# Modulated attention layer: latent and differential attention, gates, projections and layer norm

A Trainium2 kernel in Tile, and a series of changes to it. Each change is traced through the code, then its result is given.

The kernel runs in three phases, each with its own tile pools on SBUF and PSUM, and passes most intermediate results between them through DRAM scratch tiles. The first phase transposes and modulates blocks of tokens into `hts`, loads slices of `w_in` through `weights`, and projects them with TensorE as three products of high and low parts. Between pairs of projection tiles, `run` interleaves units of 256 tokens that `normed` normalises and `up` projects into keys, values and queries. The second phase computes both attentions with ScalarE, VectorE and DMA transposes, and the third applies gates, output projections, the residual and the layer norm. Order between engines comes from the tracked reads and writes of tiles, and a tile's slot is granted again only after its last reader.

## The inputs

The reference program's inputs, by name, type and shape:

~~~text
x: float32 [1, 2048, 1024]
c: float32 [1, 1024]
ctx: float32 [1, 256, 1024]
c_ctx: float32 [1024]
w_mod: float32 [1, 1024, 3072]
b_mod: float32 [1, 3072]
w_in: float32 [1, 1024, 5280]
mla_q_norm: float32 [1, 384]
mla_kv_norm: float32 [1, 256]
w_uq: float32 [1, 384, 768]
w_ukv: float32 [1, 256, 1024]
diff_lambda: float32 [1, 4, 64]
diff_subln: float32 [1, 128]
w_oa: float32 [1, 512, 1024]
w_ob: float32 [1, 512, 1024]
w_out: float32 [1, 1024, 1024]
ln_g: float32 [1, 1024]
ln_b: float32 [1, 1024]
~~~

## The kernel

This version passes the check below. Parts that the changes do not touch are left out, as marked.

~~~python
import math
from contextlib import ExitStack
import concourse.bass as bass
import concourse.tile as tile
from concourse import mybir
from concourse.masks import make_identity
from concourse._compat import with_exitstack
F32 = mybir.dt.float32
F32R = mybir.dt.float32r
F16 = mybir.dt.float16
I32 = mybir.dt.int32
AF = mybir.ActivationFunctionType
ALU = mybir.AluOpType
PSUM = bass.MemoryType.PSUM
DRAM = bass.MemoryType.DRAM
P = 128
D = 1024
NL = 2048
NC = 256
NT = NL + NC
KT = D // P
NKT = NT // P
H = 8
G = 4
LN_EPS = 1e-5
RMS_EPS = 1e-6
SUB_EPS = 1e-5
MLA_SCALE = 96.0 ** -0.5
DIFF_SCALE = 64.0 ** -0.5
LAM_INIT = 0.8 - 0.6 * math.exp(0.0)
ALPHA = 2.0 ** 0.25
PSC = 16384.0
LN_PSC = math.log(PSC)
VSC = 16384.0
WJ = 4
TBB = 1
STB = 3
BTB = 8
TPB = 4
FILL = (0.45, 0.6)
NG = 21
FK = 4
FO = 512
FB = 1
WZ0 = 1
WZT = 2
RB = 2
YR = 2
LOADC = 0.15
LEAD = 1
SPN = 3
ACC0 = 1.0
O_CQ, O_CKV, O_KR, O_GA, O_DQ, O_DK, O_DV, O_GD, O_MG = (
    0, 384, 640, 672, 1184, 1696, 2208, 2720, 3232)
MASK8 = [i ^ 8 for i in range(32)]
MASK16 = [i ^ 16 for i in range(32)]
@with_exitstack
def layer_kernel(ctx: ExitStack, tc: tile.TileContext, x, c, ctxt, c_ctx, w_mod, b_mod, w_in,
                 mla_q_norm, mla_kv_norm, w_uq, w_ukv, diff_lambda, diff_subln, w_oa, w_ob, w_out,
                 ln_g, ln_b, rope_m, rope_d, out):
    nc = tc.nc
    pe, dve, act, pool, sp = nc.tensor, nc.vector, nc.scalar, nc.gpsimd, nc.sync
    LQ = act
    x, ctxt = x[0], ctxt[0]
# ... lines 65 to 67 left out
    cp = ctx.enter_context(tc.tile_pool(name="consts", bufs=1))
    dr = ctx.enter_context(tc.tile_pool(name="scratch", bufs=1, space=DRAM))
    def dram(name, shape, dt):
        return dr.tile(shape, dt, tag=name, name=name)
# ... lines 72 to 87 left out
    ident = cp.tile([P, P], F32, tag="ident", name="ident")
    make_identity(nc, ident)
    ones = cp.tile([P, P], F32, tag="ones", name="ones")
    pool.memset(ones, 1.0)
    ones_r = cp.tile([P, P], F32R, tag="ones_r", name="ones_r")
    act.copy(ones_r, ones)
    def split(t32, hi, lo, eng_hi=act, eng_lo=dve):
        if eng_hi is act:
            act.copy(hi, t32)
        else:
            eng_hi.tensor_copy(hi, t32)
        eng_lo.tensor_tensor(lo, t32, hi.bitcast(F32) if hi.dtype == F32R else hi, op=ALU.subtract)
    def mm3(ps, w, m, first, last):
        (wh, wl), (mh, ml) = w, m
        pe.matmul(ps, wh, mh, start=first, stop=False)
        pe.matmul(ps, wh, ml, start=False, stop=False)
        pe.matmul(ps, wl, mh, start=False, stop=last)
    def rsqrt(tp, ms, n):
        r = tp.tile([P, 8], F32, tag="rs", name="rs_r", bufs=3)[:, :n]
        act.activation(r, ms, AF.Sqrt)
        dve.reciprocal(r, r)
        q = tp.tile([P, 8], F32, tag="rs", name="rs_q", bufs=3)[:, :n]
        dve.tensor_tensor(q, r, r, op=ALU.mult)
        dve.tensor_tensor(q, q, ms, op=ALU.mult)
        dve.tensor_scalar(q, q, -0.5, 1.5, op0=ALU.mult, op1=ALU.add)
        dve.tensor_tensor(q, q, r, op=ALU.mult)
        return q
    def row_rsqrt(tp, ps, s2, cnt, eps):
        parts = [tp.tile([P, 256], F32R, tag="t", name="s2p") for _ in range(2)]
        split(s2, parts[0], parts[1])
        for l in range(2):
            pe.matmul(ps, ones_r, parts[l], start=(l == 0), stop=(l == 1))
        ms, r, q = [tp.tile([P, 256], F32, tag="t", name=nm) for nm in ("ms", "rr", "rq")]
        dve.tensor_scalar(ms, ps, 1.0 / cnt, eps, op0=ALU.mult, op1=ALU.add)
        act.activation(r, ms, AF.Abs_reciprocal_sqrt)
        dve.tensor_tensor(q, r, r, op=ALU.mult)
        dve.scalar_tensor_tensor(q, q, -0.5, ms, op0=ALU.mult, op1=ALU.mult)
        dve.scalar_tensor_tensor(q, q, 1.5, r, op0=ALU.add, op1=ALU.mult)
        return q
    def rdma(o, i):
        return sp.dma_start(o.bitcast(F32) if o.dtype == F32R else o, i.bitcast(F32) if i.dtype == F32R else i)
    cols = cp.tile([P, 22], F32, tag="cols", name="cols")
    s1, shf = [[cp.tile([P, 2, 2], F32, tag=f"{nm}{jj}", name=f"{nm}{jj}") for jj in range(4)] for nm in ("s1", "shf")]
    sc = cp.tile([P, KT, 2], F32, tag="sc", name="sc")
    lamc = cp.tile([P, 4], F32, tag="lamc", name="lamc")
    subc = cp.tile([P, 1], F32, tag="subc", name="subc")
    vmax = cp.tile([P, 2, 36], F32, tag="vmax", name="vmax")
    pool.memset(vmax, 0.0)
    vsc = cp.tile([P, 4], F32, tag="vsc", name="vsc")
    zs = [cp.tile([P, 2, H + G], F32, tag=f"zs{u}", name=f"zs{u}") for u in range(8)]
    wi = w_in.rearrange("(j p) n -> p j n", p=P)
    with ExitStack() as st:
        ps_t = st.enter_context(tc.tile_pool(name="ppt", bufs=2, space=PSUM))
        ps_b = st.enter_context(tc.tile_pool(name="ppb", bufs=2, space=PSUM))
        ps_p = st.enter_context(tc.tile_pool(name="ppp", bufs=4, space=PSUM))
        hf_p = st.enter_context(tc.tile_pool(name="pxf", bufs=2, side="right"))
        xp = st.enter_context(tc.tile_pool(name="px", bufs=5, side="right"))
        rp = st.enter_context(tc.tile_pool(name="pwr", bufs=2, side="right"))
        wp = st.enter_context(tc.tile_pool(name="pww", bufs=2, side="right"))
        hp0 = st.enter_context(tc.tile_pool(name="ph0", bufs=1))
        mst = ExitStack()
        sp0 = mst.enter_context(tc.tile_pool(name="pm0", bufs=1))
        mp = mst.enter_context(tc.tile_pool(name="pm1", bufs=8))
        cc = sp0.tile([P, 2, KT], F32, tag="cc", name="cc")
        sp.dma_start(cc[:, 0, :], c[0].rearrange("(p j) -> p j", j=KT))
        sp.dma_start(cc[:, 1, :], c_ctx.rearrange("(p j) -> p j", j=KT))
        th = sp0.tile([P, 2, KT], F32, tag="th", name="th")
# ... lines 155 to 157 left out
        sc32 = sp0.tile([P, KT, 32], F32, tag="sc32", name="sc32")
        pool.memset(sc32, 0.0)
        dve.tensor_copy(sc32[:, :, 0:2], sc)
        rows = sp0.tile([22, P], F32, tag="rows", name="rows")
# ... lines 162 to 165 left out
        pr = ps_t.tile([P, 512], F32, tag="pt", name="pr")
# ... lines 167 to 169 left out
        lb = sp0.tile([P, 4, 64], F32, tag="lb", name="lb")
        act.dma_start(lb, diff_lambda[0].rearrange("a b -> (a b)").partition_broadcast(P))
        lpr = sp0.tile([P, 2, 64], F32, tag="lpr", name="lpr")
        dve.tensor_tensor(lpr, lb[:, 0:4:2, :], lb[:, 1:4:2, :], op=ALU.mult)
        lsum = sp0.tile([P, 2], F32, tag="lsum", name="lsum")
        dve.tensor_reduce(lsum, lpr, axis=mybir.AxisListType.X, op=ALU.add)
        lex = sp0.tile([P, 4], F32, tag="lex", name="lex")
# ... lines 177 to 184 left out
        sel = sp0.tile([P, 2], F32, tag="sel", name="sel")
        dve.tensor_reduce(sel, ident.rearrange("p (k r) -> p r k", r=32)[:, 0:2, :], axis=mybir.AxisListType.X, op=ALU.add)
        mrow = sp0.tile([P, 2048], F32, tag="mrow", name="mrow")
        def modulation(jj):
            pm = ps_b.tile([P, 512], F32, tag="pb", name="pm")
            for e in range(2):
                q = 4 * e + jj
                cs = slice(q * 256, (q + 1) * 256)
                wmt = mp.tile([P, KT, 256], F32, tag="wmt", name="wmt")
                sp.dma_start(wmt, wm[:, :, cs])
                pq = ps_p.tile([P, 512], F32, tag="pp", name="pq")
# ... lines 196 to 203 left out
            for e, dst in enumerate((shf[jj], s1[jj])):
                c0 = 8 * e + 2 * jj
                dve.tensor_tensor(dst, pmv[:, 2 * e:2 * e + 2, :], cols[:, c0:c0 + 2].unsqueeze(2).broadcast_to((P, 2, 2)), op=ALU.add)
            dve.tensor_scalar(s1[jj], s1[jj], 1.0, None, op0=ALU.add)
        hts = {}
        last_x = [None]
        def load_x(bi):
            src = x[(bi - 1) * 512:bi * 512, :] if bi > 0 else ctxt
            xt = []
            for r in range(4 if bi > 0 else 2):
                t = xp.tile([P, D], F32, tag="xt", name="xt")
                last_x[0] = sp.dma_start(t, src[r * P:(r + 1) * P, :]).ins
                xt.append(t)
            return xt
        def build_h(bi, xt, jj):
            lat = bi > 0
            i = 0 if lat else 1
            n = 512 if lat else 256
            slot = 0 if not lat else 1 + (bi - 1) % 2
            h = (hp if lat else hp0).tile([P, 2, 2, n], F32R, tag=f"hT{slot}_{jj}", name=f"hT{bi}_{jj}")
            for a in range(2):
                j = 2 * jj + a
                pt = ps_t.tile([P, 512], F32, tag="pt", name="pt")
                for r in range(n // P):
                    pe.transpose(pt[:, r * P:(r + 1) * P], xt[r][:, j * P:(j + 1) * P], ident)
                hf = hf_p.tile([P, 512], F32, tag="hf", name="hf")
                scale, shift = s1[jj][:, a, i:i + 1], shf[jj][:, a, i:i + 1]
                act.activation(h[:, 0, a, :], pt[:, :n], AF.Identity, bias=shift, scale=scale)
                dve.tensor_scalar(hf[:, :n], pt[:, :n], scale, shift, op0=ALU.mult, op1=ALU.add)
                (dve if a else pool).tensor_tensor(h[:, 1, a, :], hf[:, :n], h[:, 0, a, :].bitcast(F32), op=ALU.subtract)
            hts.setdefault(bi, []).append(h)
        def build_all(bi):
            xt = load_x(bi)
            for jj in range(4):
                build_h(bi, xt, jj)
        ready = {}
        def weights(c0, m):
            if c0 in ready:
                return ready.pop(c0)
            w, nj, mt = [], WJ * P // max(m, P), max(m, P)
            for j0 in range(0, KT, nj):
                raw = rp.tile([P, nj, mt], F32, tag="raw", name="raw", bufs=2 * KT // WJ)
                sp.dma_start(raw[:, :, :m], wi[:, j0:j0 + nj, c0:c0 + m])
                hl = [wp.tile([P, nj, mt], F32R, tag=f"w{i}", name=f"w{i}", bufs=2 * KT // WJ) for i in range(2)]
                split(raw[:, :, :m], hl[0][:, :, :m], hl[1][:, :, :m] if m >= P else hl[0][:, :, m:2 * m], eng_lo=pool)
                w += [[t[:, j, :] for t in hl] for j in range(nj)]
            return w
        xt0 = load_x(0)
        for jj in range(4):
            modulation(jj)
            build_h(0, xt0, jj)
        for t in range(2):
            c0 = O_CKV + t * P
            ready[c0] = weights(c0, P)
        mst.close()
        bw = st.enter_context(tc.tile_pool(name="bw", bufs=1))
        bt = st.enter_context(tc.tile_pool(name="bt", bufs=BTB))
        sq = st.enter_context(tc.tile_pool(name="pst", bufs=STB))
        tp = st.enter_context(tc.tile_pool(name="pt_", bufs=TPB))
        hp = st.enter_context(tc.tile_pool(name="ph", bufs=1))
        csp = st.enter_context(tc.tile_pool(name="pcs", bufs=2))
        def project(w, bi, m, sub):
            n = 512 if bi > 0 else 256
            pp = ps_p.tile([P, 512], F32, tag="pp", name="pp")
            for j in range(KT):
                h = hts[bi][j // 2][:, :, j % 2, :]
                first, last = j == 0, j == KT - 1
                if m == P:
                    mm3(pp[:, :n], w[j], (h[:, 0], h[:, 1]), first, last)
                elif m < P:
                    for l in ((0, 1) if first else (1, 0)):
                        pe.matmul(pp[:(2 - l) * m, :n], w[j][0][:, :(2 - l) * m], h[:, l],
                                  start=(first and l == 0), stop=(last and l == 0))
            if m > P:
                for r in range(2):
                    ts = slice((2 * sub + r) * P, (2 * sub + r + 1) * P)
                    for j in range(KT):
                        h = hts[bi][j // 2][:, :, j % 2, ts]
                        mm3(pp[:, r * m:(r + 1) * m], (h[:, 0], h[:, 1]), w[j], j == 0, j == KT - 1)
                n = 256
            return pp, n, (256 + (bi - 1) * 512 if bi > 0 else 0) + sub * 256, (bi - 1) * 512
        def roped(tpool, pp, m, n, mask, tb):
            sh = tpool.tile([P, n], F32, tag="t", name="sh")
            qa = tpool.tile([P, n], F32, tag="t", name="qa")
            dve.stream_shuffle(sh[:m], pp[:m, :n], mask)
            dve.tensor_tensor(qa[:m], pp[:m, :n], tb[:m, 0, :], op=ALU.mult)
            pool.tensor_tensor(sh[:m], sh[:m], tb[:m, 1, :], op=ALU.mult)
            dve.tensor_tensor(qa[:m], qa[:m], sh[:m], op=ALU.add)
            return qa
        def paired(tiles, blocks):
            while tiles:
# ... lines 295 to 297 left out
                for bi in blocks:
                    if bi not in hts:
                        build_all(bi)
                    for (c0, m, done), w in zip(pair, ws):
                        if bi > 0 or not (c0 < O_CKV or O_DQ <= c0 < O_DK):
                            for sub in range(2 if m > P and bi > 0 else 1):
                                done(bi, *project(w, bi, m, sub))
                yield
        def tiles_c():
            def done(dst, k_side):
                def f(bi, pp, n, k0, i0):
                    o = csp.tile([P, 512], F32, tag="o", name="o")
                    act.copy(o[:, :n], pp[:, :n])
                    c0 = k0 if k_side else i0
                    sp.dma_start(dst[:, c0:c0 + n], o[:, :n])
                return f
            return ([(O_CKV + t * P, P, done(ckv_s[t], True)) for t in range(2)] +
                    [(O_CQ + t * P, P, done(cq_s[t], False)) for t in range(3)])
        def tiles_qk(blocks):
            b0 = max(blocks[0], 1)
            td = sq.tile([P, 2, 1024], F32, tag="td", name="td", bufs=1)
            sp.dma_start(td, rope_d[:, :, (b0 - 1) * 512:(b0 + 1) * 512])
            def done(t):
                m = P if t >= 0 else 32
                def f(bi, pp, n, k0, i0):
                    s = sq.tile([P, 2, 512], F32R, tag="st", name="st")
                    src = pp
                    if t < 0:
                        src = tp.tile([P, n], F32, tag="t", name="krl")
                        act.copy(src[:m], pp[m:2 * m, :n])
                        dve.tensor_tensor(src[:m], src[:m], pp[:m, :n], op=ALU.add)
                    if bi > 0:
                        if t >= 0:
                            tb = td[:, :, (bi - b0) * 512:(bi - b0 + 1) * 512]
                        else:
                            tb = sq.tile([32, 2, 512], F32, tag="st", name="tbk")
                            sp.dma_start(tb, rope_m[0:32, :, i0:i0 + 512])
                        src = roped(tp, src, m, 512, MASK16 if t >= 0 else MASK8, tb)
                    split(src[:m, :n], s[:m, 0, :n], s[:m, 1, :n])
                    if t < 0:
                        rdma(kr_s[:, :, k0:k0 + n], s[:m, :, :n])
                        return
                    for a in range(2):
                        sa = s[a * 64:(a + 1) * 64, :, :n]
                        if t < 4:
                            rdma(dk_s[t][:, :, a, k0:k0 + n].rearrange("l d n -> d l n"), sa)
                        else:
                            rdma(dq_s[t - 4][:, a, :, i0:i0 + n], sa)
                return f
            return ([(O_KR, 32, done(-1))] + [(O_DK + t * P, P, done(t)) for t in range(4)] +
                    [(O_DQ + t * P, P, done(4 + t)) for t in range(4)])
        def abs_max(kind, col, pp):
            dve.tensor_reduce(vmax[:, kind, col:col + 1], pp, axis=mybir.AxisListType.X, op=ALU.max,
                              apply_absolute_value=True)
        def tiles_v():
            def done(t):
                def f(bi, pp, n, k0, i0):
                    abs_max(1, t // 2 * 9 + k0 // 256, pp)
                    o = csp.tile([P, 512], F32, tag="o", name="ov")
                    act.copy(o, pp)
                    for r in range(2):
                        sp.dma_start(vd_s[:, t:t + 2, k0 // P + r, :], o[:, r * 256:(r + 1) * 256].rearrange("p (t d) -> p t d", d=P))
                return f
            return [(O_DV + t * P, 2 * P, done(t)) for t in (0, 2)]
        def tiles_gates():
            def done(t):
                def f(bi, pp, n, k0, i0):
                    o = csp.tile([P, 512], F32, tag="o", name="o")
                    act.activation(o, pp, AF.Tanh, scale=0.5)
                    if t < 8:
                        dve.scalar_tensor_tensor(o, o, 1.0, pp, op0=ALU.add, op1=ALU.mult)
                    sp.dma_start(gt_s[:, t, i0:i0 + 512], o)
                return f
            return [(O_GA + t * P if t < 4 else O_GD + (t - 4) * P, P, done(t)) for t in range(24)]
        wuq = [bw.tile([P, 3, 768], F32R, tag=f"wuq{i}", name=f"wuq{i}") for i in range(2)]
        wkv = [bw.tile([P, 2, 1024], F32R, tag=f"wkv{i}", name=f"wkv{i}") for i in range(2)]
        def up_weights():
            for k in range(2):
                raw = xp.tile([P, D], F32, tag="xt", name="rawk")
                src = w_ukv[k * P:(k + 1) * P, :].rearrange("p (h d) -> p h d", h=H)
                sp.dma_start(raw[:, :512].rearrange("p (h d) -> p h d", h=H), src[:, :, 0:64])
                sp.dma_start(raw[:, 512:].rearrange("p (h d) -> p h d", h=H), src[:, :, 64:128])
                split(raw, wkv[0][:, k, :], wkv[1][:, k, :], eng_lo=pool)
            for k in range(3):
                raw = xp.tile([P, D], F32, tag="xt", name="rawq")
                src = w_uq[k * P:(k + 1) * P, :].rearrange("p (h d) -> p h d", h=H)
                sp.dma_start(raw[:, :512].rearrange("p (h d) -> p h d", h=H), src[:, :, 0:64])
                sp.dma_start(raw[:, 512:768].rearrange("p (h d) -> p h d", h=H), src[:, :, 64:96])
                split(raw[:, :768], wuq[0][:, k, :], wuq[1][:, k, :], eng_lo=pool)
        def normed(ui):
            lat = ui > 0
            k0, i0 = ui * 256, (ui - 1) * 256
            cn = []
            for lo_k, hi_k, src, c0 in ((3, 5, ckv_s, k0), (0, 3, cq_s, i0)):
                if lo_k == 0 and not lat:
                    continue
                nk = hi_k - lo_k
                cf = [bt.tile([P, 256], F32, tag="t", name="cf") for _ in range(nk)]
                s2 = []
                for k in range(nk):
                    sp.dma_start(cf[k], src[k][:, c0:c0 + 256])
                    s2.append(bt.tile([P, 256], F32, tag="t", name="s2"))
# ... lines 400 to 402 left out
                pr = ps_t.tile([P, 512], F32, tag="pt", name="prow")
                r = row_rsqrt(bt, pr[:, :256], s2[0], P * nk, RMS_EPS)
                ck = []
                for k in range(nk):
                    if k % 2 == 0:
                        cp2 = xp.tile([P, 2, 2, 256], F32R, tag="xt", name="cn")
# ... lines 409 to 414 left out
        def up(ui, cn):
            lat = ui > 0
            k0, i0 = ui * 256, (ui - 1) * 256
            def two(wt, nk, ck, c0):
                pb = ps_b.tile([P, 2, 256], F32, tag="pb", name="pb")
                for a in range(2):
                    for k in range(nk):
                        cs = slice(c0 + a * P, c0 + (a + 1) * P)
                        mm3(pb[:, a, :], (wt[0][:, k, cs], wt[1][:, k, cs]), (ck[k][:, 0, :], ck[k][:, 1, :]),
                            k == 0, k == nk - 1)
                return pb
            for tt in range(2):
                pb = two(wkv, 2, cn[0], tt * 256)
                s = sq.tile([P, 2, 2, 256], F32R, tag="st", name="kst")
# ... lines 429 to 431 left out
            for a in range(2):
                pb = ps_b.tile([P, 512], F32, tag="pb", name="pbv")
# ... lines 434 to 437 left out
                o = csp.tile([P, 512], F32, tag="o", name="vo")
# ... lines 439 to 442 left out
            tb = bt.tile([P, 2, 256], F32, tag="tb", name="tb", bufs=TBB)
            sp.dma_start(tb, rope_m[:, :, i0:i0 + 256])
            for tt in range(3):
                pb = two(wuq, 3, cn[1], tt * 256)
                s = sq.tile([P, 2, 2, 256], F32R, tag="st", name="qst")
# ... lines 448 to 456 left out
        def value_scale(kind):
            vm = bt.tile([P, 256], F32, tag="t", name="vm")
            dve.tensor_reduce(vm[:, 0:1], vmax[:, kind, :], axis=mybir.AxisListType.X, op=ALU.max)
            pvm = ps_t.tile([1, 512], F32, tag="pt", name="pvm")
            pe.transpose(pvm[:, :P], vm[:, 0:1], ident)
            vrow = bt.tile([1, 256], F32, tag="t", name="vrow")
            dve.tensor_reduce(vrow[:, 0:1], pvm[:, :P], axis=mybir.AxisListType.X, op=ALU.max)
            dve.tensor_scalar(vrow[:, 0:1], vrow[:, 0:1], 1e-30, 1.0 / VSC, op0=ALU.max, op1=ALU.mult)
            dve.tensor_copy(vrow[:, 1:2], vrow[:, 0:1])
            pvb = ps_t.tile([P, 512], F32, tag="pt", name="pvb")
            pe.matmul(pvb[:, 0:2], ones[0:1, :], vrow[:, 0:2], start=True, stop=True)
            act.copy(vsc[:, 2 + kind:3 + kind], pvb[:, 0:1])
            dve.reciprocal(vsc[:, kind:kind + 1], vsc[:, 2 + kind:3 + kind])
        def residual_gate():
            for hf in range(2):
                ga = tp.tile([P, 512], F32, tag="t", name="ga")
                for q in range(4):
                    wmt = xp.tile([P, KT, P], F32, tag="xt", name="wmg")
                    sp.dma_start(wmt, wm[:, :, 2048 + (4 * hf + q) * P:2048 + (4 * hf + q + 1) * P])
                    gq = ga[:, q * P:(q + 1) * P]
                    for j in range(KT):
                        if j == 0:
                            dve.tensor_scalar(gq, wmt[:, j, :], sc[:, j, 0:1], None, op0=ALU.mult)
                        else:
                            dve.scalar_tensor_tensor(gq, wmt[:, j, :], sc[:, j, 0:1], gq, op0=ALU.mult, op1=ALU.add)
                pg = ps_t.tile([1, 512], F32, tag="pt", name="pg")
                pe.matmul(pg, ones[:, 0:1], ga, start=True, stop=True)
                grow = bt.tile([1, 512], F32, tag="tb", name="grow", bufs=TBB)
                sp.dma_start(grow, b_mod[2048 + hf * 512:2560 + hf * 512].rearrange("(o n) -> o n", o=1))
                dve.tensor_tensor(grow, pg, grow, op=ALU.add)
                dve.tensor_scalar(grow, grow, 0.25, None, op0=ALU.mult)
                sp.dma_start(gr_s[:, hf * 512:(hf + 1) * 512], grow)
        def run(tiles, blocks, ups=()):
            ups = list(ups)
            cn = normed(ups[0]) if ups else None
            for _ in paired(tiles, blocks):
                if ups:
                    nx = normed(ups[1]) if len(ups) > 1 else None
                    up(ups.pop(0), cn)
                    cn = nx
        run(tiles_c(), (0, 1, 2))
        up_weights()
        run(tiles_qk((0, 1, 2)), (0, 1, 2), range(5))
        run(tiles_v(), (0, 1, 2))
        residual_gate()
        run(tiles_gates(), (1, 2))
        run(tiles_c(), (3, 4))
        for bi, jj in ((b, j) for b in (3, 4) for j in range(4)):
            with tc.issue_after(last_x[0]):
                rdma(hT_s[bi - 3][:, :, 2 * jj:2 * jj + 2, :], hts[bi][jj])
        qk = tiles_qk((3, 4))
        run(tiles_v(), (3, 4), range(5, 7))
        run(qk[:4], (3, 4), range(7, 9))
        value_scale(1)
        run(qk[4:] + tiles_gates()[NG:], (3, 4))
        value_scale(0)
    with ExitStack() as st:
        kp, qp_, vp = {}, {}, {}
        kp[1] = st.enter_context(tc.tile_pool(name="ck1", bufs=3))
        qp_[1] = st.enter_context(tc.tile_pool(name="cq1", bufs=1))
        vr = st.enter_context(tc.tile_pool(name="cvr", bufs=2))
        vp[1] = st.enter_context(tc.tile_pool(name="cv1", bufs=1))
        kp[0] = st.enter_context(tc.tile_pool(name="ck0", bufs=3))
        qp_[0] = st.enter_context(tc.tile_pool(name="cq0", bufs=2))
        spool = st.enter_context(tc.tile_pool(name="cs", bufs=5))
        sm = st.enter_context(tc.tile_pool(name="csm", bufs=12))
        vp[0] = st.enter_context(tc.tile_pool(name="cv0", bufs=1))
        op_ = st.enter_context(tc.tile_pool(name="co", bufs=1))
        ptp = st.enter_context(tc.tile_pool(name="cpt", bufs=4))
        p16 = st.enter_context(tc.tile_pool(name="c16", bufs=4))
        fh = st.enter_context(tc.tile_pool(name="fh", bufs=4, side="right"))
        fr = st.enter_context(tc.tile_pool(name="fr", bufs=FB, side="right"))
        fw = st.enter_context(tc.tile_pool(name="fw", bufs=FB, side="right"))
        fo = st.enter_context(tc.tile_pool(name="fo", bufs=1, side="right"))
        ps_s = st.enter_context(tc.tile_pool(name="cps", bufs=3, space=PSUM))
        ps_f = st.enter_context(tc.tile_pool(name="cpf", bufs=1, space=PSUM))
        ps_o = st.enter_context(tc.tile_pool(name="cpo", bufs=1, space=PSUM))
        lq = [sp]
        def ldma(o, i):
            lq[0].dma_start(o.bitcast(F32) if o.dtype == F32R else o, i.bitcast(F32) if i.dtype == F32R else i)
        def gate_weights(t, j0):
            c0 = O_GA + t * P if t < 4 else O_GD + (t - 4) * P
            w = [fw.tile([P, FK, P], F32R, tag=f"w{i}", name=f"fw{i}") for i in range(2)]
            raw = fr.tile([P, FK, P], F32, tag="raw", name="fraw")
            lq[0].dma_start(raw, wi[:, j0:j0 + FK, c0:c0 + P])
            split(raw, w[0], w[1], eng_lo=pool)
            return w
        def gate_units():
            ws = []
            for b in range(2, 4):
                hs = []
                for jj in range(4):
                    h = fh.tile([P, 2, 2, 512], F32R, tag="h", name="fhT")
# ... lines 550 to 558 left out
                for t in range(NG):
                    pp = ps_f.tile([P, 512], F32, tag="pf", name="pf")
# ... lines 561 to 569 left out
                    for c0 in range(0, 512, FO):
                        o = fo.tile([P, FO], F32, tag="fo", name="fo")
# ... lines 572 to 580 left out
        def after(ins):
            return tc.issue_after(ins) if ins is not None else ExitStack()
        def fill(n):
            acc[0] += n
            while acc[0] >= 1.0:
                with after(mark[0]), tc.high_priority(offset=-2000):
                    acc[0] -= next(filler, 1.0)
        def softmax_tile(qk, ks, scale, shift, zsum):
            s = spool.tile([P, NT], F32, tag="s", name="s")
            z = sm.tile([P, 4], F32, tag="z", name="z")
            for g in range(3):
                ps = ps_s.tile([P, 1024], F32, tag="ps", name="ps")
# ... lines 593 to 610 left out
        def new_pts():
            return [ptp.tile([P, 2, 9, 2, P], F16, tag="pt", name="pt") for _ in range(2)]
        def transposed(pts, i, s, shared):
            for e in range(2):
                hl = p16.tile([P, 2, 1152], F16, tag="hl", name="hl")
                se = s[:, e * 1152:(e + 1) * 1152]
                act.copy(hl[:, 0], se)
                (dve if shared and e else pool).tensor_tensor(hl[:, 1], se, hl[:, 0], op=ALU.subtract)
                sp.dma_start_transpose(pts[e][:, :, :, i, :].rearrange("p l k q -> p (l k) q"),
                                       hl.rearrange("p l n -> p (l n)"))
        def pt_part(pts, kt, l):
            return pts[kt // 9][:, l, kt % 9].rearrange("p i q -> p (i q)")
        def av_end(po, dst):
            o = op_.tile([P, 256], F32, tag="o", name="o")
            dve.tensor_copy(o, po)
            LQ.dma_start(dst, o)
        def diff_av(pts, vv, dst, parts):
            po = ps_o.tile([P, 256], F32, tag="po", name="po")
            for kt in range(NKT):
                for i, (w, l) in enumerate(((0, 0), (0, 1), (1, 0))):
                    pe.matmul(po, vv[:, w, kt, :], pt_part(pts, kt, l), start=(kt == 0 and i == 0),
                              stop=(kt == NKT - 1 and i == 2))
                if (kt + 1) * parts % NKT < parts and kt < NKT - 1:
                    yield
            av_end(po, dst)
        def mla_av(pts, vv, dst):
            po = ps_o.tile([P, 256], F32, tag="po", name="po")
            def high(kts):
                for kt in kts:
                    pe.matmul(po, vv[:, kt, :], pt_part(pts, kt, 0), start=(kt == 0), stop=(kt == NKT - 1))
            def low(kts):
                for kt in kts:
                    c0 = kt % 2 * 64
                    pe.matmul(po[c0:c0 + 64], vv[:, kt, 0:64], pt_part(pts, kt, 1), start=False, stop=False)
# ... lines 645 to 650 left out
        def load_q(kind, h, u):
            q0 = u * 256
            if kind == 0:
                qt = qp_[0].tile([P, 2, 256], F32R, tag="q0", name="q0")
                ldma(qt[0:64], qn_s[h // 2][(h % 2) * 64:(h % 2) * 64 + 64, :, q0:q0 + 256])
                ldma(qt[64:96], qr_s[h // 4][(h % 4) * 32:(h % 4) * 32 + 32, :, q0:q0 + 256])
            else:
                qt = qp_[1].tile([P, 2, 2, 256], F32R, tag="q1", name="q1")
                for e in range(2):
                    ldma(qt[e * 64:(e + 1) * 64], dq_s[h][:, :, :, q0:q0 + 256])
            return qt
        def mla_soft(h, u, qt, ks, pts):
            for i in range(2):
                qs = qt[0:96, :, i * P:(i + 1) * P]
                k_hi, k_lo = (lambda k: k[0:96, 0, :]), (lambda k: k[0:96, 1, :])
                s = softmax_tile([(qs[:, 0, :], k_hi), (qs[:, 0, :], k_lo), (qs[:, 1, :], k_hi)], ks, MLA_SCALE, LN_PSC,
                                 zs[u][:, i, h:h + 1])
                transposed(pts, i, s, n_ >= len(units) - 2)
                yield
        def diff_soft(h, u, qt, ks, pts):
            for i in range(2):
                def scores(m, shift, zsum):
                    qs = qt[:, m, :, i * P:(i + 1) * P]
                    km = (lambda k: k[:, m, :])
                    return softmax_tile([(qs[:, 0, :], km), (qs[:, 1, :], km)], ks, DIFF_SCALE, shift, zsum)
# ... lines 676 to 678 left out
                w = sm.tile([P, 3], F32, tag="w", name="w")
# ... lines 680 to 685 left out
        def load_k(kind, h):
            ks = []
            for g in range(3):
                k = kp[kind].tile([P, 2, 768], F32R, tag=f"k{kind}", name=f"k{kind}")
                cs = slice(g * 768, (g + 1) * 768)
                if kind == 0:
                    ldma(k[0:64], kn_s[h // 2][(h % 2) * 64:(h % 2) * 64 + 64, :, cs])
                    ldma(k[64:96], kr_s[:, :, cs])
                else:
                    ldma(k, dk_s[h][:, :, :, cs].rearrange("l d m n -> (l d) m n"))
                ks.append(k)
            return ks
        def load_v(kind, h):
            sv = vsc[:, kind:kind + 1]
            if kind == 0:
                vt = vp[0].tile([P, NKT, P], F16, tag="va", name="va")
                hi, lo = vt[:, :, 0:64], vt[:, :, 64:128]
                src = va_s[:, h // 2, :, (h % 2) * 64:(h % 2) * 64 + 64]
            else:
                vt = vp[1].tile([P, 2, NKT, P], F16, tag="vd", name="vd")
# ... lines 706 to 708 left out
            for t in range(0, NKT, nt):
                raw = vr.tile([P, nt, 64 * (1 + kind)], F32, tag="vr", name="vraw")
# ... lines 711 to 719 left out
        LAG = 4
        PRE = 0
# ... lines 722 to 749 left out
                def job(parts, kind=kind, h=h, u=u, pts=pts):
                    c0 = u * 256
                    if u == 0:
                        vs_[kind] = load_v(kind, h)
                    vv = vs_[kind]
                    if kind == 0:
                        return mla_av(pts, vv, oa_s[h][u].rearrange("l d q -> (l d) q"))
                    return diff_av(pts, vv, od_s[:, h, c0:c0 + 256], parts)
# ... lines 758 to 760 left out
    with ExitStack() as st:
        def pool_(es, name, bufs, side=None):
            return es.enter_context(tc.tile_pool(name=name, bufs=bufs, side=side))
# ... lines 764 to 768 left out
        ps_z0 = st.enter_context(tc.tile_pool(name="e2p0", bufs=1, space=PSUM))
        def split_row(name, src, k, cs, p, raws, gate=None):
            w = [p.tile([P, cs.stop - cs.start], F32R, tag=f"{name}{i}", name=f"{name}{i}") for i in range(2)]
            for c0 in range(cs.start, cs.stop, 512):
                raw = raws[0].tile([P, 512], F32, tag=raws[1], name="rawe")
                sp.dma_start(raw, src[k * P:(k + 1) * P, c0:c0 + 512])
                if gate is not None:
                    pool.tensor_tensor(raw, raw, gate[:, c0:c0 + 512], op=ALU.mult)
                split(raw, *(t[:, c0 - cs.start:c0 - cs.start + 512] for t in w))
            return w
        with ExitStack() as s1_:
# ... lines 780 to 783 left out
            ps_y = s1_.enter_context(tc.tile_pool(name="e1p", bufs=4, space=PSUM))
            ps_r = s1_.enter_context(tc.tile_pool(name="e1pr", bufs=1, space=PSUM))
            def gated(b):
                cs = slice(b * 256, (b + 1) * 256)
                od = ip.tile([P, G, 256], F32, tag="od", name="od", bufs=1)
                rdma(od, od_s[:, :, cs])
                gt = ip.tile([P, KT, 256], F32, tag="g", name="g", bufs=1)
                rdma(gt, gt_s[:, 0:KT, cs])
                pss = ps_r.tile([P, 512], F32, tag="r", name="pss")
                for i in range(8):
                    if i % 4 == 0:
                        s2 = ip.tile([P, 2, 256], F32, tag="s2", name="s2", bufs=1)
                        act.activation(s2, od[:, i // 2:i // 2 + 2, :], AF.Square)
                    pe.matmul(pss[:, i:i + 1], s2[:, i // 2 % 2, (i % 2) * P:(i % 2 + 1) * P], ones[:, 0:1], start=True, stop=True)
                rz = tp.tile([P, 2, H + G], F32, tag="rz", name="rz", bufs=2)
# ... lines 799 to 801 left out
                cd = tp.tile([P, 8], F32, tag="cd", name="cd", bufs=2)
                dve.tensor_copy(cd.rearrange("p (g i) -> p i g", i=2), rz[:, :, H:])
                ms = tp.tile([P, 8], F32, tag="ms", name="ms", bufs=1)
# ... lines 805 to 810 left out
                for k in range(KT):
                    if k % 2 == 0:
                        pr = ps_r.tile([P, 2, 256], F32, tag="r", name="prow")
                        if k < 4:
                            zx = tp.tile([P, 2, 4, 64], F32, tag="zx", name="zx", bufs=1)
# ... lines 816 to 821 left out
                    uf = tp.tile([P, 256], F32, tag="t", name="uf")
                    if k < 4:
                        ab = ip.tile([P, 2, 256], F32, tag="ab", name="ab")
# ... lines 825 to 832 left out
                    u = ups[b % 2].tile([P, 2, 256], F32R, tag="u", name="u")
# ... lines 834 to 836 left out
            def wo_half(hf):
                return [split_row(f"wo{hf}{k}", w_oa if k < 4 else w_ob, k % 4, slice(hf * 512, (hf + 1) * 512), wpb if hf else wpa[k >= 6],
                                  (ups[hf], "u")) for k in range(KT)]
# ... lines 840 to 842 left out
            for b in range(8):
                cs = slice(b * 256, (b + 1) * 256)
                us, nxt = nxt, (gated(b + 1) if b < 7 else None)
                if b == WZ0:
                    gb = wzp.tile([P, D], F32, tag="gb", name="gb")
                    rdma(gb, gr_s[0].partition_broadcast(P))
                    wz = []
                for t in range(KT):
                    mg = gp.tile([P, 2, 256], F32, tag="mg", name="mg")
# ... lines 852 to 855 left out
                    py = ps_y.tile([P, 2, 256], F32, tag="py", name="py")
# ... lines 857 to 862 left out
                    y = gp.tile([P, 256], F32, tag="y", name="y")
                    pool.tensor_tensor(y, mg[:, 0, :], mg[:, 1, :], op=ALU.add)
                    rdma(y_s[b][:, t, :], y)
        yp = st.enter_context(tc.tile_pool(name="e2y", bufs=3))
        yr = st.enter_context(tc.tile_pool(name="e2r", bufs=YR))
        xp = st.enter_context(tc.tile_pool(name="e2x", bufs=3))
        cb = st.enter_context(tc.tile_pool(name="e2c", bufs=1))
        sm = st.enter_context(tc.tile_pool(name="e2s", bufs=4))
        zp = st.enter_context(tc.tile_pool(name="e2z", bufs=3))
        ps_z = st.enter_context(tc.tile_pool(name="e2p", bufs=3, space=PSUM))
        bc = cb.tile([P, 2, D], F32, tag="bc", name="bc")
        sp.dma_start(bc[:, 0, :], ln_g[0].partition_broadcast(P))
        sp.dma_start(bc[:, 1, :], ln_b[0].partition_broadcast(P))
        NTT = NL // P
        for t in range(NTT):
            y = ip.tile([P, 2, KT, P], F32R, tag="g", name="yt0", bufs=1) if t == 0 else \
                yp.tile([P, 2, KT, P], F32R, tag="y", name="yt")
            raw = ip.tile([P, KT, P], F32, tag="ab", name="yr0") if t == 0 else yr.tile([P, KT, P], F32, tag="yr", name="yr")
            sp.dma_start(raw, y_s[t // 2][:, :, t % 2 * P:(t % 2 + 1) * P])
            split(raw, y[:, 0], y[:, 1])
            xt = ip.tile([P, D], F32, tag="od", name="xt0", bufs=1) if t == 0 else xp.tile([P, D], F32, tag="x", name="xt")
            sp.dma_start(xt, x[t * P:(t + 1) * P, :])
            pz = (ps_z if t % 4 else ps_z0).tile([P, 2, 512], F32, tag="pz", name="pz")
            z = zp.tile([P, D], F32, tag="z", name="z")
            bs = sm.tile([P, 2, 6], F32, tag="bs", name="bs")
# ... lines 888 to 899 left out
            mv = sm.tile([P, 2], F32, tag="mv", name="mv")
            dve.bn_aggr(mv, bs)
            ve = sm.tile([P, 1], F32, tag="ve", name="ve")
# ... lines 903 to 911 left out
_INS = ['x', 'c', 'ctx', 'c_ctx', 'w_mod', 'b_mod', 'w_in', 'mla_q_norm', 'mla_kv_norm', 'w_uq', 'w_ukv',
        'diff_lambda', 'diff_subln', 'w_oa', 'w_ob', 'w_out', 'ln_g', 'ln_b']
_OUTS = [((1, NL, D), 'float32')]
# ... lines 915 to 918 left out
    def table(dim):
        half = dim // 2
        nf = half // 2
        inv = (np.float32(10000.0) ** (-np.arange(nf, dtype=np.float32) / np.float32(nf))).astype(np.float32)
        res = np.zeros((P, 2, NL), np.float32)
        for p in range(P):
            d = p % dim
            ang = (pos[d // half] * inv[d % nf]).astype(np.float32).astype(np.float64)
            res[p, 0] = np.cos(ang)
            res[p, 1] = np.sin(ang) * (-1.0 if d % half < nf else 1.0)
        return res
    return table(32), table(64)
def kernel(**inputs):
# ... lines 932 to 939 left out
    for name, a in given:
        a = _np.ascontiguousarray(a)
        arrays[f"in_{name}_dram"] = a
        args.append(nc.dram_tensor(f"in_{name}_dram", a.shape, _mybir.dt.from_np(a.dtype), kind="ExternalInput").ap())
    for i, (shape, dtype) in enumerate(_OUTS):
        dt = _mybir.dt.from_np(_np.dtype(dtype))
        args.append(nc.dram_tensor(f"out_{i}_dram", shape, dt, kind="ExternalOutput").ap())
# ... lines 947 to 951 left out
~~~

## The check

Each version is built for the chip and then run in the instruction-level simulator with its race detector on. The run must end, and the outputs must be finite and agree with the reference within bounds. A version can fail by a data race (a PSUM bank conflict among them), a semaphore race, a deadlock, NaN or inf, wrong values, a read of memory that it has not written, or a refusal by the build. The simulator fills memory that was never written with NaN and refuses most reads of bytes that still belong to an earlier tile. Tile gives a tile its slot at its first write; tiles of one tag take their slots in the order in which the code first writes them, while other ready work may be reordered; a deadlock over slots is found when the kernel is built.

## Change 1, to the kernel above

~~~diff
--- before.py
+++ after.py
@@ -496,8 +496,8 @@
                     cn = nx
         run(tiles_c(), (0, 1, 2))
         up_weights()
-        run(tiles_qk((0, 1, 2)), (0, 1, 2), range(5))
-        run(tiles_v(), (0, 1, 2))
+        run(tiles_qk((0, 1, 2)), (0, 1, 2), range(4))
+        run(tiles_v(), (0, 1, 2), (4,))
         residual_gate()
         run(tiles_gates(), (1, 2))
         run(tiles_c(), (3, 4))
~~~

The fifth up-projection unit moves from the run over tiles_qk to the following run over tiles_v, both for blocks 0, 1 and 2. Two things are to be checked: whether paired yields often enough in each run for units 0 to 4 each to pass through up once, and whether the xt and t slots taken by normed for unit 4 can be granted in their new code order.

`run` pops one unit at each yield in `up(ups.pop(0), cn)`. The kernel above passes with `range(5)` over the nine tiles of `tiles_qk` and `range(5, 7)` over the two of `tiles_v`, and no other line serves those units, so these lists yield at least five times and twice. The yield stands outside `for bi in blocks`. Four units and one unit therefore each pass through `up` once. Unit 4 reads `ckv_s` columns 1024:1280 and `cq_s` columns 768:1024, which `tiles_c` wrote for block 2.

`normed(4)` takes three `cn` tiles of tag xt, and px has five slots. It now follows `up(3)` in code, which holds the last reads of unit 3's tiles. Blocks 0 to 2 are already in `hts`, so no `load_x` intervenes, and `up(4)` precedes the first `wmg`.

For tag t, three `cf`, three `s2` and two `s2p` make eight, which is `BTB`. `ms`, `rr` and `rq` can take the three slots that `split` of `s2[0]` and the two `ones_r` matmuls return. Every wait points to earlier code.

Verdict: it passes the check.

Result: the version passed the check.

## Change 2, on top of change 1

~~~diff
--- before.py
+++ after.py
@@ -34,6 +34,7 @@
 VSC = 16384.0
 WJ = 4
 TBB = 1
+RWB = 3
 STB = 3
 BTB = 8
 TPB = 4
@@ -270,18 +271,10 @@
                 first, last = j == 0, j == KT - 1
                 if m == P:
                     mm3(pp[:, :n], w[j], (h[:, 0], h[:, 1]), first, last)
-                elif m < P:
-                    for l in ((0, 1) if first else (1, 0)):
-                        pe.matmul(pp[:(2 - l) * m, :n], w[j][0][:, :(2 - l) * m], h[:, l],
-                                  start=(first and l == 0), stop=(last and l == 0))
-            if m > P:
-                for r in range(2):
-                    ts = slice((2 * sub + r) * P, (2 * sub + r + 1) * P)
-                    for j in range(KT):
-                        h = hts[bi][j // 2][:, :, j % 2, ts]
-                        mm3(pp[:, r * m:(r + 1) * m], (h[:, 0], h[:, 1]), w[j], j == 0, j == KT - 1)
-                n = 256
-            return pp, n, (256 + (bi - 1) * 512 if bi > 0 else 0) + sub * 256, (bi - 1) * 512
+                else:
+                    ts = slice(sub * P, (sub + 1) * P)
+                    mm3(pp[:, :m], (h[:, 0, ts], h[:, 1, ts]), w[j], first, last)
+            return pp, n, (256 + (bi - 1) * 512 if bi > 0 else 0) + sub * P, (bi - 1) * 512
         def roped(tpool, pp, m, n, mask, tb):
             sh = tpool.tile([P, n], F32, tag="t", name="sh")
             qa = tpool.tile([P, n], F32, tag="t", name="qa")
@@ -300,7 +293,7 @@
                         build_all(bi)
                     for (c0, m, done), w in zip(pair, ws):
                         if bi > 0 or not (c0 < O_CKV or O_DQ <= c0 < O_DK):
-                            for sub in range(2 if m > P and bi > 0 else 1):
+                            for sub in range(1 if m == P else 4 if bi > 0 else 2):
                                 done(bi, *project(w, bi, m, sub))
                 yield
         def tiles_c():
@@ -318,25 +311,12 @@
             td = sq.tile([P, 2, 1024], F32, tag="td", name="td", bufs=1)
             sp.dma_start(td, rope_d[:, :, (b0 - 1) * 512:(b0 + 1) * 512])
             def done(t):
-                m = P if t >= 0 else 32
                 def f(bi, pp, n, k0, i0):
                     s = sq.tile([P, 2, 512], F32R, tag="st", name="st")
                     src = pp
-                    if t < 0:
-                        src = tp.tile([P, n], F32, tag="t", name="krl")
-                        act.copy(src[:m], pp[m:2 * m, :n])
-                        dve.tensor_tensor(src[:m], src[:m], pp[:m, :n], op=ALU.add)
                     if bi > 0:
-                        if t >= 0:
-                            tb = td[:, :, (bi - b0) * 512:(bi - b0 + 1) * 512]
-                        else:
-                            tb = sq.tile([32, 2, 512], F32, tag="st", name="tbk")
-                            sp.dma_start(tb, rope_m[0:32, :, i0:i0 + 512])
-                        src = roped(tp, src, m, 512, MASK16 if t >= 0 else MASK8, tb)
-                    split(src[:m, :n], s[:m, 0, :n], s[:m, 1, :n])
-                    if t < 0:
-                        rdma(kr_s[:, :, k0:k0 + n], s[:m, :, :n])
-                        return
+                        src = roped(tp, pp, P, 512, MASK16, td[:, :, (bi - b0) * 512:(bi - b0 + 1) * 512])
+                    split(src[:, :n], s[:, 0, :n], s[:, 1, :n])
                     for a in range(2):
                         sa = s[a * 64:(a + 1) * 64, :, :n]
                         if t < 4:
@@ -344,7 +324,7 @@
                         else:
                             rdma(dq_s[t - 4][:, a, :, i0:i0 + n], sa)
                 return f
-            return ([(O_KR, 32, done(-1))] + [(O_DK + t * P, P, done(t)) for t in range(4)] +
+            return ([(O_DK + t * P, P, done(t)) for t in range(4)] +
                     [(O_DQ + t * P, P, done(4 + t)) for t in range(4)])
         def abs_max(kind, col, pp):
             dve.tensor_reduce(vmax[:, kind, col:col + 1], pp, axis=mybir.AxisListType.X, op=ALU.max,
@@ -352,13 +332,25 @@
         def tiles_v():
             def done(t):
                 def f(bi, pp, n, k0, i0):
-                    abs_max(1, t // 2 * 9 + k0 // 256, pp)
+                    abs_max(1, t // 2 * NKT + k0 // P, pp[:, :256])
                     o = csp.tile([P, 512], F32, tag="o", name="ov")
-                    act.copy(o, pp)
-                    for r in range(2):
-                        sp.dma_start(vd_s[:, t:t + 2, k0 // P + r, :], o[:, r * 256:(r + 1) * 256].rearrange("p (t d) -> p t d", d=P))
+                    m = 256 if t else 288
+                    act.copy(o[:, :m], pp[:, :m])
+                    sp.dma_start(vd_s[:, t:t + 2, k0 // P, :], o[:, :256].rearrange("p (t d) -> p t d", d=P))
+                    if t:
+                        return
+                    pk = ps_t.tile([32, 512], F32, tag="pt", name="pk")
+                    pe.transpose(pk[:, :P], o[:, 256:288], ident)
+                    src = pk
+                    if bi > 0:
+                        tb = bt.tile([32, 2, P], F32, tag="t", name="tbk")
+                        sp.dma_start(tb, rope_m[0:32, :, k0 - NC:k0 - NC + P])
+                        src = roped(bt, pk, 32, P, MASK8, tb)
+                    s = bt.tile([32, 2, P], F32R, tag="t", name="krs")
+                    split(src[:32, :P], s[:, 0, :], s[:, 1, :])
+                    rdma(kr_s[:, :, k0:k0 + P], s)
                 return f
-            return [(O_DV + t * P, 2 * P, done(t)) for t in (0, 2)]
+            return [(O_DV, 2 * P + 32, done(0)), (O_DV + 2 * P, 2 * P, done(2))]
         def tiles_gates():
             def done(t):
                 def f(bi, pp, n, k0, i0):
~~~

The O_KR projection moves from tiles_qk into a 288-column tile of tiles_v, projected 128 tokens at a time and transposed, and a constant RWB is added. Two things are to be checked: whether columns 256:288 of the tile that weights loads at O_DV hold the O_KR columns, and whether the w0 and w1 tiles that project needs at once fit in their slots.

`weights` still loads `wi[:, j0:j0 + nj, c0:c0 + m]`. For `O_DV` = 2208 and m = 288 these are columns 2208:2496, so positions 256:288 hold 2464:2496, the start of the second value tile, while `O_KR` is 640. This fault would put wrong values into `kr_s`, but only when the kernel runs. Slots are granted earlier, while it is built.

`nj` is `WJ * P // max(m, P)` = 512 // 288 = 1, so the loop over `KT` = 8 makes eight w0 tiles. Tag w0 has `bufs=2 * KT // WJ` = 4. The tiles for j = 0 to 3 take all four, and `act.copy(hi, t32)` for j = 4 waits for one.

Those four return only after ten groups (2 + 4 + 4 in blocks 0, 1 and 2) have read them. The first group needs `w[4]` to finish its sum, so its `done` never empties `pp`. The fifth group waits for one of four pp slots and never reads `w[0]`. No w0 slot returns, and the circle is closed.

Verdict: it deadlocks.

Result: the version deadlocked.

~~~text
DeadlockException: Deadlock detected!
Tile w0_2696 (needed by I-2698, InstTensorCopy from kernel.py::97) is waiting for a slot of tag 'w0' (without tag= or offset=, a tile's tag is its name) of pool 'pww' (bufs=4); all of that tag's slots are held by w0_2672, w0_2678, w0_2684, w0_2690.
Tile raw_3278 (needed by I-3279, InstDMACopy from kernel.py::247) is waiting for a slot of tag 'raw' (without tag= or offset=, a tile's tag is its name) of pool 'pwr' (bufs=4); all of that tag's slots are held by raw_2694, raw_2700, raw_2706, raw_2712.
Tile pp_2874 (needed by I-2875, InstMatmult from kernel.py::103) is waiting for a slot of tag 'pp' (without tag= or offset=, a tile's tag is its name) of pool 'ppp' (bufs=4); all of that tag's slots are held by pp_2718, pp_2753, pp_2788, pp_2831.
[cut]
~~~

## Change 3, to the kernel above

~~~diff
--- before.py
+++ after.py
@@ -501,8 +501,8 @@
         residual_gate()
         run(tiles_gates(), (1, 2))
         run(tiles_c(), (3, 4))
-        for bi, jj in ((b, j) for b in (3, 4) for j in range(4)):
-            with tc.issue_after(last_x[0]):
+        for bi in (3, 4):
+            for jj in range(4):
                 rdma(hT_s[bi - 3][:, :, 2 * jj:2 * jj + 2, :], hts[bi][jj])
         qk = tiles_qk((3, 4))
         run(tiles_v(), (3, 4), range(5, 7))
~~~

The DMAs that store hts for blocks 3 and 4 into hT_s are issued from two nested loops, without the issue_after edge to last_x[0]. Two things are to be checked: whether each rdma into hT_s still waits for every write of its hts[bi][jj], and whether the order left to the sp queue contains no cycle with load_x and its xt slots.

`rdma` reads the whole of `hts[bi][jj]`. `build_h` writes that tile four times: for each `a`, `act.activation` fills `h[:, 0, a, :]`, and `dve` or `pool` fills `h[:, 1, a, :]`. The tracked read of the tile makes the DMA wait for all four. `issue_after` adds only a scheduling edge on the sp queue, so its removal takes away no data wait. The nested loops visit the same eight pairs with the same destination slices.

A store of block 3 may now stand on the sp queue ahead of loads of block 4. It waits for block 3's `h`, hence for the four xt tiles of `load_x(3)`, which fit the five slots, and for hT1 slots returned by block 1's projections. None of these needs a DMA of `load_x(4)`.

In the other direction, xt slots come back from the transposes in `build_h`, which depend on no store into `hT_s`. The hT slots of blocks 3 and 4 have no later taker. Nothing that feeds a load of block 4 waits for a store into `hT_s`, so the queue holds no cycle.

Verdict: it passes the check.

Result: the version passed the check.

## Change 4, to the kernel above

~~~diff
--- before.py
+++ after.py
@@ -240,12 +240,15 @@
         def weights(c0, m):
             if c0 in ready:
                 return ready.pop(c0)
-            w, nj, mt = [], WJ * P // max(m, P), max(m, P)
+            w, nj, mt = [], WJ if m <= P else WJ // 2, max(m, P)
             for j0 in range(0, KT, nj):
                 raw = rp.tile([P, nj, mt], F32, tag="raw", name="raw", bufs=2 * KT // WJ)
-                sp.dma_start(raw[:, :, :m], wi[:, j0:j0 + nj, c0:c0 + m])
+                mc = min(m, 2 * P)
+                sp.dma_start(raw[:, :, :mc], wi[:, j0:j0 + nj, c0:c0 + mc])
+                if m > mc:
+                    sp.dma_start(raw[:, :, mc:m], wi[:, j0:j0 + nj, O_KR:O_KR + m - mc])
                 hl = [wp.tile([P, nj, mt], F32R, tag=f"w{i}", name=f"w{i}", bufs=2 * KT // WJ) for i in range(2)]
-                split(raw[:, :, :m], hl[0][:, :, :m], hl[1][:, :, :m] if m >= P else hl[0][:, :, m:2 * m], eng_lo=pool)
+                split(raw, hl[0], hl[1], eng_lo=pool)
                 w += [[t[:, j, :] for t in hl] for j in range(nj)]
             return w
         xt0 = load_x(0)
~~~

In weights, the group size nj is computed differently, columns past 256 come from O_KR, and split takes whole tiles instead of the first m columns. Two things are to be checked: whether every column of raw that split reads has been written for each m in use, and whether w[j][0][:, m:2 * m] holds the low part that project multiplies when m is 32.

The tiles in use have m of 128, 256 and 32. For 128 and 256 both `mt` and `mc` equal m, so the DMA fills `raw`. The 32-column tile is `(O_KR, 32, done(-1))`, first in `tiles_qk`: `mt` is 128, `nj` is 4 and `mc` is 32. The DMA writes `raw[:, :, :32]`, and the second DMA is skipped. `split(raw, hl[0], hl[1], eng_lo=pool)` then reads all 128 columns, of which 32:128 were never written. The five tiles of `tiles_c` have by then sent ten raw tiles through four slots, so those bytes still belong to an earlier raw. The read in `act.copy(hi, t32)` is refused.

For m = 32 `project` multiplies `w[j][0][:, :(2 - l) * m]`, with the low part expected in columns 32:64. That part now lies in `hl[1]`, and 32:64 of `hl[0]` copy the stale bytes. `done(-1)` adds the resulting rows `pp[m:2 * m, :n]` to the key, so a chip would compute wrong values too. `split` precedes every matmul on the tile, so the unwritten read is met first.

Verdict: it reads memory that it has not written, or goes out of bounds.

Result: the version read memory that it had not written, or went out of bounds.

~~~text
RuntimeError: Attempt to read data for sbuf tensor raw_1098 (id: 157) accessed memory that's potentially conflicting with
  - raw_848 (line 245, id: 123)
~~~
